# A change to a kernel

A Trainium2 kernel in raw Bass. Each change is traced through the code before it is run; then its result is given, and at the end why.

## The inputs

From the reference program:

~~~python
D_MODEL = 1024
BATCH = 1
SEQ = 512
DEPTH = 1
DEC_BATCH = 1
DEC_SEQ = 64
PAST_LEN = 256
CHUNK = 64
Q_BLOCK = 128
N_MEM = 256
FOX_HEADS = 8
FOX_HEAD_DIM = 64
FOX_WIDTH = FOX_HEADS * FOX_HEAD_DIM
MLA_HEADS = 8
MLA_NOPE_DIM = 64
MLA_ROPE_DIM = 32
MLA_V_DIM = 64
MLA_WIDTH = MLA_HEADS * MLA_V_DIM
MLA_Q_RANK = 384
MLA_KV_RANK = 256
MIX_WIDTH = FOX_WIDTH + MLA_WIDTH
MEM_HEADS = 4
MEM_HEAD_DIM = 128
MEM_WIDTH = MEM_HEADS * MEM_HEAD_DIM
D_FF = -(-8 * D_MODEL // (3 * 256)) * 256
ROPE_THETA = 10000.0
RMS_EPS = 1e-6
FORGET_BIAS_INIT = 3.0
FOX_SCALE = FOX_HEAD_DIM ** -0.5
MLA_SCALE = (MLA_NOPE_DIM + MLA_ROPE_DIM) ** -0.5
MEM_SCALE = MEM_HEAD_DIM ** -0.5
IN_SPLITS = (FOX_WIDTH, FOX_WIDTH, FOX_WIDTH, FOX_HEADS, MLA_Q_RANK, MLA_KV_RANK, MLA_ROPE_DIM)
IN_WIDTH = 3 * FOX_WIDTH + FOX_HEADS + MLA_Q_RANK + MLA_KV_RANK + MLA_ROPE_DIM
kernel_name = "hybrid_fox_mla_streaming_step"
~~~

The reference program's inputs, by name, type and shape:

~~~text
x_prompt: float32 [1, 512, 1024]
x_sample: float32 [1, 64, 1024]
mem_prompt: float32 [1, 256, 1024]
cache_fox_k: float32 [1, 1, 256, 8, 64]
cache_fox_v: float32 [1, 1, 256, 8, 64]
cache_fox_logf: float32 [1, 1, 256, 8]
cache_mla_ckv: float32 [1, 1, 256, 256]
cache_mla_kr: float32 [1, 1, 256, 32]
cache_mem_k: float32 [1, 1, 256, 4, 128]
cache_mem_v: float32 [1, 1, 256, 4, 128]
g_mix: float32 [1, 1024]
w_in: float32 [1, 1024, 2216]
b_f: float32 [1, 8]
g_cq: float32 [1, 384]
w_uq: float32 [1, 384, 768]
g_ckv: float32 [1, 256]
w_ukv: float32 [1, 256, 1024]
g_fox_out: float32 [1, 512]
g_mla_out: float32 [1, 512]
w_o: float32 [1, 1024, 1024]
g_mem_src: float32 [1, 1024]
w_mk: float32 [1, 1024, 512]
w_mv: float32 [1, 1024, 512]
g_mem: float32 [1, 1024]
w_mq: float32 [1, 1024, 512]
w_mo: float32 [1, 512, 1024]
g_ffn: float32 [1, 1024]
w_gate: float32 [1, 1024, 2816]
w_up: float32 [1, 1024, 2816]
w_down: float32 [1, 2816, 1024]
g_final: float32 [1024]
~~~

## The kernel

This version passes the check below. Parts that the changes do not touch are left out, as marked.

~~~python
from contextlib import ExitStack
import numpy as np
import concourse.bass as bass
from concourse import mybir
F32 = mybir.dt.float32
F32R = mybir.dt.float32r
BF16 = mybir.dt.bfloat16
ALU = mybir.AluOpType
ACT = mybir.ActivationFunctionType
AX = mybir.AxisListType.X
D = 1024
TP, TS = 512, 64
T = TP + TS
HT = T // 2
PAST = 256
NK = TP + PAST + TS
# ... lines 17 to 21 left out
KT = D // 128
FT = FF // 128
TT = 5
# ... lines 25 to 40 left out
Y_POOL = 2
# ... lines 42 to 59 left out
G_MIX, G_CQ, G_CKV, G_OUT, G_MEM, G_FFN, G_FIN, G_SRC, G_BF = 0, 8, 11, 13, 21, 29, 37, 45, 53
# ... lines 61 to 67 left out
def build(nc, i_, o_, cum_dram):
# ... lines 69 to 80 left out
    gains, c = place("gains", [128, 64], F32, c)
    small, c = place("small", [128, 96], F32, c)
    ones, c = place("ones", [128, 8], F32, c)
    rstd, c = place("rstd", [128, T], F32, c)
    sqbase = c
    sqacc, c = place("sqacc", [128, TT * 128], F32, c)
    tmpbase = c
    tmp2, c = place("tmp2", [128, 2, T], F32, c)
# ... lines 89 to 116 left out
    xb, _ = place("xb", [128, KT, T], F32, xbase)
# ... lines 118 to 173 left out
    hf, c2 = place("hf", [128, KT, T], F32, rbase + 4 * T * 4)
# ... lines 175 to 189 left out
    with ExitStack() as ctx:
        ps = ctx.enter_context(nc.psum_tensor("ps", [128, 8, 512], F32))
# ... lines 192 to 202 left out
        def need(eng, s, value, i=0, per=0):
            if isinstance(i, int):
                if value + per * i > 0:
                    eng.wait_ge(s, value + per * i)
            else:
                eng.wait_ge(s, i * per + value)
# ... lines 209 to 216 left out
        s_init, s_mask, s_zero = sem("s_init"), sem("s_mask"), sem("s_zero")
# ... lines 218 to 220 left out
        n_col, n_sd, n_rc, n_row, n_rs, s_rc2 = (sem("n_col"), sem("n_sd"), sem("n_rc"), sem("n_row"), sem("n_rs"),
                                                 sem("s_rc2"))
        r_x, r_sq, r_acc, r_hi, r_lo = sem("r_x"), sem("r_sq"), sem("r_acc"), sem("r_hi"), sem("r_lo")
# ... lines 224 to 252 left out
        s_gr, s_hf, s_silu, y_pool, s_hidhi, s_hidlo = (sem("s_gr"), sem("s_hf"), sem("s_silu"), sem("y_pool"), sem("s_hidhi"),
                                                     sem("s_hidlo"))
        w_load = [sem("w_load0"), sem("w_load1")]
        w_vec, w_copy, t_f, x_hf, s_dsc = sem("w_vec"), sem("w_copy"), sem("t_f"), sem("x_hf"), sem("s_dsc")
        s_y, s_yst, d_half = sem("s_y"), sem("s_yst"), sem("d_half")
        past = slice(T, NK)
# ... lines 259 to 283 left out
        x_low = slice(0, HT)
        x_high = slice(HT, T)
# ... lines 286 to 321 left out
        def low_done(eng, j, p):
            if j in W_POOL:
                reach(eng, g_lo, 4 + W_POOL[j], 3, p)
            elif p == (0, None):
# ... lines 326 to 357 left out
        def half_a(c):
            return slice(64 * (c % 2), 64 * (c % 2) + 64)
        def half_b(c):
            return slice(64 - 64 * (c % 2), 128 - 64 * (c % 2))
# ... lines 362 to 364 left out
        def _(pe):
# ... lines 366 to 370 left out
            def wide(pair, kn, w, x, first=True, last=True, k0=0, wait_k=None):
                for k in range(kn):
                    if wait_k is not None:
                        wait_k(k)
                    for half in range(2):
                        c = slice(half * HT, half * HT + HT)
# ... lines 377 to 390 left out
            pe.wait_ge(s_init, 1)
            for _ in range(WARM):
                nc.tensor.matmul(ps[0:64, 7, 0:64], sqacc[:, T:T + 64], sqacc[:, T:T + 64], start=True, stop=True)
            for b in range(4):
                for kk in range(2):
# ... lines 396 to 398 left out
                    elif k == 1 or kk == 0:
# ... lines 400 to 403 left out
                    for m, half in order:
# ... lines 405 to 408 left out
                            c = slice(half * HT, half * HT + HT)
# ... lines 410 to 418 left out
            pe.wait_ge(s_init, 1)
            pe.wait_ge(s_cqlo, 1)
            pe.wait_ge(s_cqsq, 1)
            columns(0, sqacc).then_inc(n_col, 1)
# ... lines 423 to 427 left out
            spread(rows2(0), small[:, S_RCM:S_RCM + 5], range(TT)).then_inc(n_row, 1)
# ... lines 429 to 431 left out
            pe.wait_ge(n_rs, 1)
# ... lines 433 to 436 left out
            for c in range(4):
# ... lines 438 to 446 left out
                if c == 0:
# ... lines 448 to 450 left out
                    columns(5, sqacc, at=5).then_inc(s_ccol, 1)
                elif c == 1:
# ... lines 453 to 456 left out
                elif c == 2:
# ... lines 458 to 465 left out
            def scores(s):
# ... lines 467 to 473 left out
                elif u == 0 and c >= H:
# ... lines 475 to 487 left out
                q = slice(128 * u, 128 * u + n)
                ks = slice(0, w) if u < 4 else slice(TP, NK)
# ... lines 490 to 495 left out
                if masked:
                    new = slice(w - n, w) if u < 4 else slice(0, TS)
# ... lines 498 to 500 left out
            def turn(s):
# ... lines 502 to 507 left out
                elif s % 2 == 0:
# ... lines 509 to 548 left out
            def head_part(i, bank, k0):
                b, half = B_QK + 3 + i // 2, i % 2
                c = slice(half * HT, half * HT + HT)
# ... lines 552 to 555 left out
            def filler(s):
# ... lines 557 to 568 left out
                for h, at in enumerate(UQ_AT):
                    if s in (at, at + 1):
# ... lines 571 to 573 left out
                        c = slice(half * HT, half * HT + HT)
# ... lines 575 to 594 left out
                for p, at in enumerate(RB_AT):
# ... lines 596 to 600 left out
                    elif s == at + 1:
                        mm = nc.tensor.transpose(ps[:, bank, 0:128], rb[:, 4, :, :].rearrange("p a b -> p (a b)"), ident[:, :])
                if s == FC_AT:
                    pe.wait_ge(s_oacc, 3)
                    mm = columns(bank, sqacc)
# ... lines 606 to 610 left out
                for m, at in enumerate(WO_AT):
                    if s in (at, at + 1):
# ... lines 613 to 615 left out
                        c = slice(half * HT, half * HT + HT)
# ... lines 617 to 627 left out
            for s in range(LAST):
# ... lines 629 to 641 left out
                elif s == 87:
# ... lines 643 to 645 left out
                elif s == 90:
                    pe.wait_ge(n_rc, 2)
                    spread(ps[:, 5, :], small[:, S_MRC:S_MRC + 2], range(2)).then_inc(n_row, 1)
                elif s == 91:
                    memory_keys(1)
                elif s == 93:
                    pe.wait_ge(s_oacc, 6)
                    pe.wait_ge(n_rs, 2)
                    columns(4, sqacc).then_inc(n_col, 1)
                elif s == 95:
# ... lines 656 to 659 left out
            spread(rows2(4), small[:, S_RCC:S_RCC + 5], range(TT)).then_inc(n_row, 1)
            def mixed(m):
# ... lines 662 to 665 left out
                elif m == 1:
                    pe.wait_ge(s_mkev, 2)
                elif m == 2:
                    pe.wait_ge(s_mkev, 4)
                else:
                    pe.wait_ge(r_acc, m - 3) if m > 3 else pe.wait_ge(r_sq, 1)
# ... lines 672 to 674 left out
            def memory_values(c):
                b = B_MV[c]
                pe.wait_ge(f_lo, b + 1)
                if c == 0:
                    pe.wait_ge(n_rs, 3)
# ... lines 680 to 692 left out
            def query(m, k0, k1, wait_k=None):
# ... lines 694 to 696 left out
                for k in range(k0, k1):
                    if wait_k is not None:
                        wait_k(k)
                    for half in range(2):
                        c = slice(half * HT, half * HT + HT)
# ... lines 702 to 705 left out
            pe.wait_ge(r_acc, 6)
            query(0, 0, 8, lambda k: pe.wait_ge(r_lo, k + 1))
            pe.wait_ge(r_acc, 7)
            columns(2, sqacc).then_inc(n_col, 1)
            memory_values(3)
            pe.wait_ge(n_rc, 4)
            spread(rows2(2), small[:, S_RCC:S_RCC + 5], range(TT)).then_inc(n_row, 1)
            pe.wait_ge(r_acc, 7)
            query(1, 0, 8)
            def mscores(s):
# ... lines 716 to 720 left out
                if s < 2:
                    pe.wait_ge(n_rs, 4)
                else:
                    pe.wait_ge(m_ex, s - 1)
                ks = slice(0, 256) if u < 4 else slice(256, 512)
                q = slice(128 * u, 128 * u + n)
                product(ps[0:n, 2 + s % 2, 0:256], (mqh[:, h, q], mql[:, h, q]), (kmh[:, h, ks], kml[:, h, ks]),
                        True, True).then_inc(m_qk, 1)
            def mturn(s):
# ... lines 730 to 734 left out
                elif s % 2 == 0:
# ... lines 736 to 742 left out
            def mvalues(h):
# ... lines 744 to 751 left out
                e = slice(128 * h, 128 * h + 128)
# ... lines 753 to 761 left out
            def memout(m, k0=0, k1=4):
                b, pair = B_MO + m // 2, PAIR_MO[m]
                if k0 == 0:
# ... lines 765 to 767 left out
                    elif m == 1:
                        pe.wait_ge(m_ex, 5 * MH)
                    elif m == 2:
                        pe.wait_ge(m_pta, 5 * MH // 2)
                        pe.wait_ge(m_ptv, 5 * MH // 2)
                    elif m > 3:
                        pe.wait_ge(r_x, 8 + m - 3)
                for k in range(k0, k1):
                    if m < 2:
                        pe.wait_ge(m_olo, k + 1)
                    for half in range(2):
                        c = slice(half * HT, half * HT + HT)
# ... lines 780 to 807 left out
            for c in range(4):
                pe.wait_ge(g_lo, c + 1)
                pe.wait_ge(r_x, 8 + (7, 6, 5, 8)[c])
                if c == 2:
                    pe.wait_ge(n_rs, 5)
                for k in range(KT):
                    if c == 0:
                        pe.wait_ge(r_lo, 8 + k + 1)
                    if c == 1 and k == 4:
# ... lines 817 to 820 left out
                        mm.then_inc(n_row, 1)
                    for half in range(2):
                        cc = slice(half * HT, half * HT + HT)
# ... lines 824 to 826 left out
                if c == 0:
                    pe.wait_ge(r_acc, 7 + 7)
                    pe.wait_ge(r_x, 8 + 8)
                    columns(7, sqacc, at=HT + 192).then_inc(n_col, 1)
            def seven(p):
                for j in range(7):
# ... lines 833 to 838 left out
                    elif j == 0:
                        reach(pe, w_copy, 2, 3, back(p))
                    elif j < 6:
# ... lines 842 to 856 left out
            def down_part(n, k0, k1):
# ... lines 858 to 860 left out
                for k in range(k0, k1):
# ... lines 862 to 864 left out
                    for half in range(2):
                        cc = slice(half * HT, half * HT + HT)
                        mm = product(ps[:, 4 * (m % 2) + 2 + half, 0:HT], [ffw(n, lo, DOWN_K[c], 128)[:, k, :] for lo in (0, 1)],
                                     [h_tile(t)[:, cc], hidlo[:, t, cc]], t == 0, t == FT - 1)
                if k1 == DOWN_K[c]:
                    mm.then_inc(g_used, 1)
            pe.wait_ge(w_vec, V_LAST + V_OVER[V_U3])
            for c in range(2):
                for k in range(0, DOWN_K[c], 2):
                    down_part(2 * c, k, k + 2)
                    down_part(2 * c + 1, k, k + 2)
            for n in range(4, 3 * KT - 3):
                m, c = DOWN[n]
                if m >= 2 and c == 0:
# ... lines 879 to 885 stand in the diff
                mm.then_inc(n_col, 1)
            def last_rows(half):
                pe.wait_ge(n_rc, 6 + half)
                for n in range(3):
                    at = S_LRC + 3 * half + n
                    mm = nc.tensor.transpose(ps[:, half, 96 * n:96 * n + 96], small[0:96, at:at + 1].to_broadcast([96, 128]),
                                             ident[0:96, 0:96])
                mm.then_inc(n_row, 1)
            pe.wait_ge(r_x, 16 + KT - 2)
            for half in range(2):
                cc = slice(half * HT, half * HT + HT)
                for c in range(3):
                    n, kn = 3 * (KT - 1) + c, DOWN_K[c]
                    if half == 0:
                        pe.wait_ge(g_lo, 4 + 3 * NW + n + 1)
                    for k in range(kn):
                        t = sum(DOWN_K[:c]) + k
                        mm = product(ps[:, 6 + half, 0:HT], [ffw(n, lo, kn, 128)[:, k, :] for lo in (0, 1)],
                                     [h_tile(t)[:, cc], hidlo[:, t, cc]], t == 0, t == FT - 1)
                        if half == 1 and t == 6:
                            last_columns(0)
                        elif half == 1 and t == 13:
                            last_rows(0)
                    if half == 1:
# ... lines 910 to 916 stand in the diff
                nc.tensor.matmul(ps[0:96, 5, n:n + 1], sqacc[:, at], ones[:, 0:1], start=True, stop=False)
                mm = nc.tensor.matmul(ps[0:96, 5, n:n + 1], tmp2[:, 0, at], ones[:, 0:1], start=False, stop=True)
            mm.then_inc(n_col, 1)
            last_rows(1)
            for n in range(3):
                at = S_LRC + 3 + n
                mm = nc.tensor.transpose(ps[:, 3, 96 * n:96 * n + 96], small[0:96, at:at + 1].to_broadcast([96, 128]), ident[0:96, 0:96])
            mm.then_inc(n_row, 1)
        @block.scalar
        def _(act):
            copy = ACT.Copy
            def activation(out, src, func=copy, **kw):
                return nc.scalar.activation(out, src, func, **kw)
            def split(b):
                act.wait_ge(f_load[b % 2], 16 * (b // 2 + 1))
                if b >= 3:
                    used(act, b - 3)
                n = BLOCK_COLS[b]
                activation(whi[:, b % 3, 0:n], wraw[:, b % 2, 0:n]).then_inc(f_hi, 1)
            eps = small[:, S_EPS:S_EPS + 1]
            def deviation(out, src, n):
                return activation(out, src, ACT.Sqrt, bias=eps, scale=1.0 / n)
# ... lines 939 to 941 left out
            for j in range(KT):
                c = slice(0, T)
                if j == 0:
                    act.wait_ge(z_x, 16)
                    activation(hhi[:, 0, 0:HT], xs[:, 0, 0:HT], scale=gains[:, G_MIX:G_MIX + 1]).then_inc(z_hi, 1)
                    c = slice(HT, T)
                act.wait_ge(s_x[j], 16)
                activation(hhi[:, j, c], xs[:, j, c], scale=gains[:, G_MIX + j:G_MIX + j + 1]).then_inc(s_hhi, 1)
                if j == 0:
                    act.wait_ge(f_load[0], 16)
                    activation(whi[:, 0, 384:768], wraw[:, 0, 384:768]).then_inc(f_hi, 1)
                if j in (1, 3):
                    split(1 + j // 2)
# ... lines 955 to 963 stand in the diff
            used(act, 3)
            activation(halves(cqhi[:, 1, :]), two(1), scale=gains[:, G_CQ + 1:G_CQ + 2]).then_inc(s_cqhi, 1)
            act.wait_ge(s_acc, 7)
            activation(halves(tmp2[:, 0, :]), two(1), ACT.Square).then_inc(s_cqsq, 1)
            split(5)
            act.wait_ge(n_col, 1)
            deviation(small[:, S_RCM:S_RCM + 5], ps[:, 0, 0:5], D).then_inc(n_sd, 1)
            used(act, B_CQ2)
            activation(halves(cqhi[:, 2, :]), two(3), scale=gains[:, G_CQ + 2:G_CQ + 3]).then_inc(s_cqhi, 1)
            activation(halves(tmp2[:, 1, :]), two(3), ACT.Square).then_inc(s_cqsq, 1)
            split(6)
            for j in range(2):
                used(act, B_CKV + j)
                activation(halves(ckvf[:, j, 0:T]), two((1, 3)[j])).then_inc(s_kvev, 1)
                if j == 0:
                    activation(halves(sqacc[:, 0:T]), two(1), ACT.Square).then_inc(s_kvsq, 1)
                    split(7)
                else:
                    act.wait_ge(s_cqacc, 1)
                    activation(halves(tmp2[:, 0, :]), two(3), ACT.Square).then_inc(s_kvsq, 1)
            split(8)
            split(9)
            act.wait_ge(s_lat, 1)
            activation(small[:, S_T10:S_T10 + 10], small[:, S_T10:S_T10 + 10], ACT.Sqrt, bias=eps).then_inc(s_lsd, 1)
            split(10)
            act.wait_ge(s_cv, 48)
            act.wait_ge(s_init, 2)
# ... lines 991 to 996 left out
            split(11)
# ... lines 998 to 1000 left out
            split(12)
            split(13)
# ... lines 1003 to 1024 left out
            split(14)
            key_hi(0)
            key_hi(1)
            split(15)
            def expo(s):
# ... lines 1030 to 1032 left out
                need(act, s_tr, s - 4)
# ... lines 1034 to 1048 left out
            def high(j):
                act.wait_ge(s_fev, nth(RB_AT[j] + 1) + 1)
                activation(hhi[:, j, :], out_of(j), scale=gains[:, G_OUT + j:G_OUT + j + 1]).then_inc(s_ohi, 1)
                if j == 0:
                    act.wait_ge(x_qlo, H)
                    act.wait_ge(x_qdup, H)
                    activation(sqacc[:, 0:T], out_of(j), ACT.Square).then_inc(s_osq, 1)
                elif j == 4:
                    act.wait_ge(s_fdone, nth(FC_AT) + 1)
                    activation(sqacc[:, 0:T], out_of(j), ACT.Square).then_inc(s_osq, 1)
                else:
# ... lines 1060 to 1063 left out
                    need(act, s_oacc, j - 2 if j < 4 else j - 3)
                    activation(tmp2[:, j % 2, :], out_of(j), ACT.Square).then_inc(s_osq, 1)
# ... lines 1066 to 1070 left out
            for s in range(LAST + 1):
# ... lines 1072 to 1098 left out
                if s in SPLIT_AT:
                    split(SPLIT_AT[s])
# ... lines 1101 to 1111 left out
                if s in (70, 71):
                    k = 4 * (s - 70)
                    act.wait_ge(s_qk, 70)
                    activation(msq[:, k:k + 4, :].rearrange("p a b -> p (a b)"), memf[:, k:k + 4, :].rearrange("p a b -> p (a b)"),
                               ACT.Square).then_inc(s_mmact, 1)
                if 74 <= s < 82:
                    k = s - 74
                    activation(memh[:, k, :], memf[:, k, :], scale=gains[:, G_SRC + k:G_SRC + k + 1]).then_inc(s_mmact, 1)
# ... lines 1120 to 1123 left out
            split(33)
            split(34)
            memory_key_hi(0)
            memory_key_hi(1)
            for m in range(8):
                act.wait_ge(r_x, m + 1)
                if m == 0:
                    activation(sqacc[:, 0:T], xa[:, 0, :], ACT.Square).then_inc(r_sq, 1)
                else:
                    need(act, r_acc, m - 2)
                    activation(two(PAIR_WOM[m]), halves(xa[:, m, :]), ACT.Square).then_inc(r_sq, 1)
                if m < 4:
                    activation(hhi[:, m, :], xa[:, m, :], scale=gains[:, G_MEM + m:G_MEM + m + 1]).then_inc(r_hi, 1)
                if m == 1:
                    split(35)
                    split(36)
                    memory_key_hi(2)
                elif m == 3:
                    split(37)
                    split(38)
                    memory_key_hi(3)
                elif m == 5:
                    split(39)
                    split(40)
            used(act, B_WOM[3])
            for m in range(4, 8):
                activation(hhi[:, m, :], xa[:, m, :], scale=gains[:, G_MEM + m:G_MEM + m + 1]).then_inc(r_hi, 1)
            split(41)
            split(42)
            act.wait_ge(n_col, 4)
            deviation(small[:, S_COL:S_COL + 5], ps[:, 2, 0:5], D).then_inc(n_sd, 1)
            split(43)
# ... lines 1156 to 1158 left out
            for t in range(2):
                activation(vmf[:, t, :], ps[:, 4 + t, :], scale=small[:, S_MRC + t:S_MRC + t + 1]).then_inc(s_mvev, 1)
            split(44)
            act.wait_ge(s_mqev, 2)
            activation(mqh[:, 1, :], mqf[:, 1, :]).then_inc(s_mqhi, 1)
            for s in range(5 * MH + 5):
# ... lines 1165 to 1171 left out
                if s < 5 * MH:
                    n = tok(u)
                    act.wait_ge(m_mx, s + 1)
                    need(act, m_tr, s - 4)
                    at = S_SUM + 10 * (h % 2) + 2 * u
                    activation(mprobs[0:n, u, :], ps[0:n, 2 + s % 2, 0:256], ACT.Exp,
                               bias=small[0:n, S_NMAX + u:S_NMAX + u + 1], accum_out=small[0:n, at:at + 1]).then_inc(m_ex, 1)
                if s in (1, 6, 21):
                    split(45 + s // 6 - s // 12)
                if s in (7, 12):
                    m = 2 + s // 12
                    act.wait_ge(s_mqev, m + 1)
                    activation(mqh[:, m, :], mqf[:, m, :]).then_inc(s_mqhi, 1)
                if s in (9, 14, 19, 24):
                    h = s // 5 - 1
                    act.wait_ge(m_pv, h + 1)
                    activation(mohi[:, h, :], rows2(6)).then_inc(m_ohi, 1)
# ... lines 1189 to 1194 stand in the diff
                    activation(sqacc[:, 0:T], xb[:, 0, :], ACT.Square).then_inc(r_sq, 1)
                else:
                    need(act, r_acc, 7 + m - 2)
                    activation(tmp2[:, m % 2, :], xb[:, m, :], ACT.Square).then_inc(r_sq, 1)
                activation(hhi[:, m, :], xb[:, m, :], scale=gains[:, G_FFN + m:G_FFN + m + 1]).then_inc(r_hi, 1)
# ... lines 1200 to 1217 stand in the diff
            def op_high(j, p):
                raw = w_raw(p)
                if p == (0, None):
                    act.wait_ge(g_used, (1, 1, 2, 2, 3, 3, 4)[j])
                else:
                    reach(act, g_used, 4 + j + 1, 7, back(p))
                if j in (0, 1, 5):
                    act.wait_ge(w_load[p[0] % 2], 32 * (p[0] // 2 + 1)) if p[1] is None else \
                        act.wait_ge(w_load[p[0] % 2], p[1] * 32 + 32 * (p[0] // 2 + 1))
                    src = raw[:, 1, 512:1024] if j == 5 else raw[:, 0, 512 * j:512 * j + 512]
                else:
                    n = W_SUM[j]
# ... lines 1230 to 1247 left out
            def gate_silu(q):
# ... lines 1249 to 1252 left out
                activation(tmp2[:, 0, :], tmp2[:, 0, :], ACT.Silu).then_inc(w_copy, 2 if q[1] is None else 1)
            def early_silu(t):
                act.wait_ge(s_gr, t + 1)
                activation(tmp2[:, 0, :], tmp2[:, 0, :], ACT.Silu).then_inc(s_silu, 1)
# ... lines 1257 to 1308 left out
                hid_high(t)
            down_part(3)
            for t in range(12, 21):
                hid_high(t)
            act.wait_ge(w_vec, V_LAST + 9)
            hid_high(21)
            for m in range(KT):
                for c in range(3):
                    n = 3 * m + c + 4
                    if n < KT * len(DOWN_K):
                        down_part(n)
                if m == KT - 2:
# ... lines 1321 to 1332 stand in the diff
                           bias=small[0:96, S_EPS:S_EPS + 1], scale=1.0 / D).then_inc(n_sd, 1)
            act.wait_ge(n_row, 8)
            activation(pp[:, 0, :], ps[:, 3, 0:HT]).then_inc(n_rs, 1)
        @block.vector
        def _(dve):
            v = nc.vector
            def gain(g, j):
                return gains[:, g + j:g + j + 1]
            v.memset(ones[:, :], 1.0)
            v.memset(small[:, 1:96], 1.0)
            v.memset(sqacc[:, T:TT * 128], 1.0)
            v.memset(sq2[:, T:TT * 128], 1.0)
            v.memset(probs[0:TS, P_AT[4] + 320:P_AT[4] + 384], 0.0)
            v.memset(small[:, S_EPS:S_EPS + 1], EPS).then_inc(s_init, 1)
            def add_square(j):
                dve.wait_ge(s_sq, j + 1)
                need(dve, s_acc, j - 1)
                v.tensor_tensor(sqacc[:, 0:T], sqacc[:, 0:T], tmp2[:, j % 2, :], ALU.add).then_inc(s_acc, 1)
# ... lines 1351 to 1356 left out
            for j in range(KT):
                c = slice(0 if j else HT, T)
# ... lines 1359 to 1364 left out
            v.memset(vst[64:128, 6, :], 0.0).then_inc(s_init, 1)
# ... lines 1366 to 1370 left out
            def cq_add(j):
                dve.wait_ge(s_cqsq, j + 1)
                need(dve, s_cqacc, j - 1)
                v.tensor_tensor(sq2[:, 0:T], sq2[:, 0:T], tmp2[:, j - 1, :], ALU.add).then_inc(s_cqacc, 1)
# ... lines 1375 to 1387 left out
            dve.wait_ge(n_row, 1)
            v.tensor_copy(rstd[:, :], rows2(0)).then_inc(n_rs, 1)
            dve.wait_ge(n_rs, 1)
            ta, tb = vst[64:96, 0:2, 0:HT], vst[64:96, 2:4, 0:HT]
            za, zb = tabk[0:8, :], ncum[:, 0:T]
            v.tensor_tensor(halves(za), two(2)[0:8], halves(rstd[0:8, :]), ALU.mult).then_inc(s_f, 1)
            v.tensor_tensor(tabk[64:128, :], tabk[64:128, :], rstd[64:128, :], ALU.mult).then_inc(s_kr, 1)
            dve.wait_ge(s_f, 1)
            v.tensor_scalar(za, za, gains[0:8, G_BF:G_BF + 1], None, ALU.add).then_inc(s_kr, 1)
# ... lines 1397 to 1407 left out
            v.tensor_tensor(sqacc[:, 0:T], sqacc[:, 0:T], tmp2[:, 0, :], ALU.add).then_inc(s_kvacc, 1)
# ... lines 1409 to 1428 left out
            v.tensor_tensor_scan(ncum[:, 0:TP], one.to_broadcast([8, TP]), lfk[:, 0:TP], 0.0, ALU.mult, ALU.subtract)\
                .then_inc(s_ncum, 1)
            dve.wait_ge(s_ncum, 1)
            v.tensor_tensor_scan(ncum[:, TP:T], one.to_broadcast([8, TS]), lfk[:, TP:T], ncum[:, NK - 1:NK],
# ... lines 1433 to 1470 left out
            for i in range(3):
                p, pair = i // 2, PAIR_QK[i]
                used(dve, B_QK + i)
                if i % 2 == 0:
# ... lines 1475 to 1477 left out
                    v.scalar_tensor_tensor(halves(qt[:, :]), two(pair), FOX_SCALE, halves(rstd[:, :]), ALU.mult, ALU.mult)\
# ... lines 1479 to 1482 left out
                else:
                    v.tensor_tensor(halves(kt[:, 0:T]), two(pair), halves(rstd[:, :]), ALU.mult).then_inc(s_qkev, 1)
# ... lines 1485 to 1491 left out
            def maxima(s):
# ... lines 1493 to 1495 left out
                need(dve, s_ex, s - 4)
# ... lines 1497 to 1510 left out
            def evicted(s):
# ... lines 1512 to 1514 left out
                if s in QK_AT:
                    i = QK_AT.index(s)
                    p, c = (i + 6) // 4, slice(i % 2 * HT, i % 2 * HT + HT)
                    if i % 4 >= 2:
                        dve.wait_ge(x_qlo, 2 * p)
                        dve.wait_ge(x_qdup, 2 * p)
                        v.scalar_tensor_tensor(qt[:, c], ps[:, bank, 0:HT], FOX_SCALE, rstd[:, c], ALU.mult, ALU.mult)\
                            .then_inc(s_fev, 1)
                    else:
# ... lines 1524 to 1526 left out
                        v.tensor_tensor(kt[:, c], ps[:, bank, 0:HT], rstd[:, c], ALU.mult).then_inc(s_fev, 1)
                for h, at in enumerate(UQ_AT):
                    if s in (at, at + 1):
# ... lines 1530 to 1532 left out
                        c = slice(half * HT, half * HT + HT)
# ... lines 1534 to 1550 left out
                for p, at in enumerate(RB_AT):
                    if s in (at, at + 1):
                        c = slice(0, TP) if s == at else slice(TP, T)
# ... lines 1554 to 1558 left out
                if s in (FR_AT, FR_AT + 1):
                    c = slice(0, TP) if s == FR_AT else slice(TP, T)
                    v.tensor_copy(rstd[:, c], ps[:, bank, 0:c.stop - c.start]).then_inc(s_fev, 1)
                for m, at in enumerate(WO_AT):
                    if s in (at, at + 1):
                        half = s - at
                        c = slice(half * HT, half * HT + HT)
# ... lines 1566 to 1569 left out
                        v.tensor_tensor(evt[:, c], ps[:, bank, 0:HT], rstd[:, c], ALU.mult).then_inc(s_fev, 1)
# ... lines 1571 to 1580 left out
            for s in range(LAST + 1):
# ... lines 1582 to 1589 left out
                if s % 10 == 0 and 10 <= s <= 80:
                    p = s // 10 - 1
                    dve.wait_ge(s_ex, 10 * p + 10)
                    need(dve, s_rb, p - 1)
# ... lines 1594 to 1613 left out
                if s == 91:
                    dve.wait_ge(n_row, 2)
                    v.tensor_copy(rmem[:, :], ps[:, 5, 0:NM]).then_inc(n_rs, 1)
                if s in (92, 93):
                    dve.wait_ge(n_rs, 2)
# ... lines 1619 to 1622 left out
                if s in (72, 73, 76):
# ... lines 1624 to 1626 left out
                    need(dve, s_mmacc, k)
# ... lines 1628 to 1633 left out
            dve.wait_ge(n_row, 3)
            dve.wait_ge(s_xa1, 16)
            v.tensor_copy(rstd[:, :], rows2(4)).then_inc(n_rs, 1)
            memory_key(2)
            dve.wait_ge(n_rs, 3)
# ... lines 1639 to 1642 left out
            def square_sum(m, at, count, source=None):
                dve.wait_ge(r_sq, at + m + 1)
                need(dve, r_acc, count + m - 1)
                v.tensor_tensor(halves(sqacc[:, 0:T]), halves(sqacc[:, 0:T]), source or halves(tmp2[:, m % 2, :]), ALU.add)\
                    .then_inc(r_acc, 1)
            for m in range(8):
# ... lines 1649 to 1652 left out
                if m > 0:
                    dve.wait_ge(r_x, m)
                v.tensor_tensor(two(PAIR_WOM[m]), two(PAIR_WOM[m]), halves(rstd[:, :]), ALU.mult).then_inc(s_wmt, 1)
                dve.wait_ge(s_wmt, m + 1)
                v.tensor_tensor(halves(xa[:, m, :]), halves(xa[:, m, :]), two(PAIR_WOM[m]), ALU.add).then_inc(r_x, 1)
# ... lines 1658 to 1661 left out
                if m >= 2:
                    square_sum(m - 1, 0, 0, two(PAIR_WOM[m - 1]))
            square_sum(7, 0, 0, two(PAIR_WOM[7]))
            for m in range(4, 8):
                low2(m)
            def norm_rows(nth_, bank):
                dve.wait_ge(n_sd, nth_)
                v.reciprocal(small[:, S_RCC:S_RCC + 5], small[:, S_COL:S_COL + 5]).then_inc(n_rc, 1)
                dve.wait_ge(n_row, nth_)
                v.tensor_copy(rstd[:, :], rows2(bank)).then_inc(n_rs, 1)
                dve.wait_ge(n_rs, nth_)
            norm_rows(4, 2)
            def query(h):
                used(dve, B_MQ[h])
                v.scalar_tensor_tensor(halves(mqf[:, h, :]), two(PAIR_MQ[h]), MEM_SCALE, halves(rstd[:, :]), ALU.mult, ALU.mult)\
# ... lines 1677 to 1683 left out
            for s in range(5 * MH + 6):
                h, u = s // 5, s % 5
                if s < 5 * MH:
                    n = tok(u)
                    dve.wait_ge(m_qk, s + 1)
                    need(dve, m_ex, s - 4)
# ... lines 1690 to 1711 left out
                    h = s // 5 - 2
                    dve.wait_ge(m_ohi, h + 1)
                    v.tensor_tensor(molo[:, h, :], rows2(6), f(mohi[:, h, :]), ALU.subtract).then_inc(m_olo, 1)
            def low3(m):
                dve.wait_ge(r_hi, 8 + m + 1)
                v.scalar_tensor_tensor(hlo[:, m, :], xb[:, m, :], gain(G_FFN, m), f(hhi[:, m, :]),
                                       ALU.mult, ALU.subtract).then_inc(r_lo, 1)
            for m in range(8):
                if m % 2:
                    used(dve, B_MO + m // 2)
                else:
                    dve.wait_ge(s_gdone, 7 + m // 2)
# ... lines 1724 to 1732 stand in the diff
                if n in (2, 4):
                    dve.wait_ge(t_f, n - 1 if n == 2 else 2)
                v.tensor_tensor(tf[:, n - 1, :, :], a, b, ALU.subtract).then_inc(t_f, 1)
            def t_rest(n):
                dve.wait_ge(r_hi, 16 + n + 1)
                v.tensor_tensor(t_lo[n], tf[:, T_OF[n] - 1, :, :], f(t_hi[n]), ALU.subtract).then_inc(r_lo, 1)
            gt, ut = tmp2[:, 0, :], tmp2[:, 1, :]
            def early_gate(t):
                dve.wait_ge(g_used, 2 * t + 1)
                v.tensor_tensor(halves(gt), two(2 * t), halves(rstd[:, :]), ALU.mult).then_inc(s_gr, 1)
            def early_hidden(t):
                dve.wait_ge(g_used, 2 * t + 2)
# ... lines 1745 to 1757 left out
                    a21 = p_a21
                v.tensor_tensor(first_sum(p), a21, a22, ALU.add).then_inc(w_vec, 1)
                sums_done(dve, 0, p)
                v.tensor_tensor(ss[:, 1, :], first_sum(p), a11, ALU.subtract).then_inc(w_vec, 1)
                sums_done(dve, 1, p)
                v.tensor_tensor(ss[:, 2, :], a12, ss[:, 1, :], ALU.subtract).then_inc(w_vec, 1)
                v.tensor_tensor(ss[:, 3, :], a11, a21, ALU.subtract).then_inc(w_vec, 1)
            def op_rest(j, p):
                reach(dve, g_hi, 4 + j + 1, 7, p)
                src = first_sum(p) if j == 4 else ss[:, W_SUM[j], :]
                v.tensor_tensor(w_operand(1, j), src, f(w_operand(0, j)), ALU.subtract).then_inc(w_vec, 1)
            first = (0, None)
# ... lines 1770 to 1778 stand in the diff
            t_sum(1, hf[:, 0:4, x_high], hf[:, 0:4, x_low])
            t_sum(2, hf[:, 4:8, x_high], tf[:, 0, :, :])
            t_sum(3, hf[:, 4:8, x_high], hf[:, 0:4, x_high])
            t_sum(4, hf[:, 4:8, x_low], tf[:, 1, :, :])
            op_rest(2, first)
            t_rest(0)
            op_rest(3, first)
            t_rest(1)
            early_gate(1)
            t_rest(2)
            op_rest(4, first)
# ... lines 1790 to 1796 stand in the diff
                else:
                    reach(dve, w_vec, V_0 - V_N + step, V_N, p)
            def gate_low(p, q):
                reach(dve, w_copy, 2, 3, q)
                reach(dve, g_used, 4 + 2, 7, q)
                reach(dve, w_vec, V_0 - V_N, V_N, p)
                v.tensor_tensor(gt[:, x_low], ps[:, 1, 0:HT], pp[:, 0, :], ALU.add).then_inc(w_vec, 1)
            def second(p, q):
                reach(dve, g_used, 4 + 3, 7, q)
                v.tensor_tensor(pp[:, 1, :], ps[:, 2, 0:HT], pp[:, 0, :], ALU.add).then_inc(w_vec, 1)
            def third(p, q):
                reach(dve, g_used, 4 + 4, 7, q)
# ... lines 1809 to 1821 left out
            def hidden(p, q):
# ... lines 1823 to 1826 left out
                v.tensor_tensor(gt, gt, rstd[:, :], ALU.mult).then_inc(w_vec, 1)
# ... lines 1828 to 1856 left out
            third(over, last)
            hid_rest(2)
            up_high(over, last)
            hid_rest(3)
            up_low(over, last)
            hidden(over, last)
            for t in range(5, FT):
                hid_rest(t)
            def residual(m, count, cols, src, scale):
                v.tensor_tensor(scale(ut[:, cols]), src, scale(rstd[:, cols]), ALU.mult).then_inc(s_dsc, 1)
                dve.wait_ge(s_dsc, count + 1)
                v.tensor_tensor(xb[:, m, cols], xb[:, m, cols], ut[:, cols], ALU.add).then_inc(r_x, 1)
# ... lines 1869 to 1881 stand in the diff
                    .then_inc(n_rc, 1)
            def outputs(half, tiles):
                cc = slice(half * HT, half * HT + HT)
                dve.wait_ge(n_row, 6 + half)
                for j in tiles:
                    v.scalar_tensor_tensor(xb[:, j, cc], xb[:, j, cc], gain(G_FIN, j), ps[:, half, 0:HT], ALU.mult, ALU.mult)\
                        .then_inc(s_y, 1)
            dve.wait_ge(d_half, 1)
            residual(KT - 1, KT - 1, x_low, ps[:, 6, 0:HT], lambda a: a)
            squares(KT - 1, x_low)
            reciprocals(0)
            outputs(0, range(4))
# ... lines 1894 to 1897 left out
            outputs(1, range(Y_POOL, 8))
        @block.gpsimd
        def _(pool):
# ... lines 1901 to 1935 left out
            def key_lo(c):
# ... lines 1937 to 1939 left out
                elif c in (0, 2):
# ... lines 1941 to 1956 left out
            for s in range(LAST + 1):
# ... lines 1958 to 1987 left out
                if s - 1 in HIGH_AT and s not in (HIGH_AT[0] + 1, HIGH_AT[4] + 1):
                    j = HIGH_AT.index(s - 1)
                    pool.wait_ge(s_osq, j + 1)
                    need(pool, s_oacc, j - 1 if j < 4 else j - 2)
                    g.tensor_tensor(sqacc[:, 0:T], sqacc[:, 0:T], tmp2[:, j % 2, :], ALU.add).then_inc(s_oacc, 1)
# ... lines 1993 to 1998 left out
                rest(b)
            memory_key_lo(0)
            memory_key_lo(1)
            rest(39)
            rest(40)
            memory_key_lo(2)
            memory_key_lo(3)
            rest(41)
            rest(42)
            for b in range(43, 49):
                rest(b)
            def remainder(c):
# ... lines 2011 to 2030 stand in the diff
                src = raw[:, 1, 512:1024] if j == 5 else raw[:, 0, 512 * j:512 * j + 512]
                g.tensor_tensor(w_operand(1, j), src, f(w_operand(0, j)), ALU.subtract).then_inc(g_lo, 1)
            def step(p):
                for j in W_POOL:
                    op_low(j, p)
            step((0, None))
            with pool.Fori(0, NW // 2 - 1) as i:
                for e in range(2):
                    step((1 + e, i))
            step((NW - 1, None))
            for n in range(KT * len(DOWN_K)):
                w = DOWN_W[n]
# ... lines 2043 to 2045 left out
            for j in range(Y_POOL):
                pool.wait_ge(r_sq, 16 + j + 1)
                g.tensor_scalar(xb[:, j, x_high], xb[:, j, x_high], gains[:, G_FIN + j:G_FIN + j + 1], None, ALU.mult).then_inc(y_pool, 1)
            pool.wait_ge(n_rs, 6)
            pool.wait_ge(y_pool, Y_POOL)
            for j in range(Y_POOL):
                g.tensor_tensor(xb[:, j, x_high], xb[:, j, x_high], pp[:, 0, :], ALU.mult).then_inc(y_pool, 1)
        @block.sync
        def _(sp):
            def load(b):
                need(sp, f_lo, b - 1)
# ... lines 2057 to 2062 left out
            sp.dma_start(gains[:, :], i_["consts"][:, C_GAIN:C_GAIN + 64]).then_inc(s_gain, 16)
# ... lines 2064 to 2080 left out
            sp.wait_ge(s_init, 2)
# ... lines 2082 to 2093 left out
            sp.dma_start(o_["kr"], krf[64:96, 0:T]).then_inc(s_out, 16)
# ... lines 2095 to 2097 left out
            sp.dma_start(o_["logf"], lfk[:, 0:T]).then_inc(s_out, 16)
            sp.wait_ge(s_kvn, 2)
            sp.dma_start(o_["ckv"].rearrange("p (k n) -> p k n", k=2), ckvf[:, :, 0:T]).then_inc(s_kvst, 16)
# ... lines 2101 to 2104 left out
            sp.dma_start(o_["fox_v"].rearrange("p (k n) -> p k n", k=TT)[:, 0:4, :], vst[:, 0:4, :]).then_inc(s_vst, 16)
            sp.dma_start(o_["fox_v"].rearrange("p (k n) -> p k n", k=TT)[0:TS, 4, :], vst[0:TS, 4, :]).then_inc(s_vst, 16)
# ... lines 2107 to 2114 left out
            def new_keys(p, ready, count):
                sp.wait_ge(ready, count)
                sp.dma_start(o_["fox_k"][:, T * p:T * p + T], kt[:, 0:T]).then_inc(s_kst[p], 16)
# ... lines 2118 to 2166 left out
            sp.dma_start(o_["mem_k"].rearrange("p (k n) -> p k n", k=MH), kmf[:, :, 0:NM]).then_inc(s_mkst, 16)
# ... lines 2168 to 2170 left out
            sp.dma_start(o_["mem_v"].rearrange("p (k n) -> p k n", k=2), vmf[:, 0:2, :]).then_inc(s_mvst, 16)
# ... lines 2172 to 2189 left out
            sp.wait_ge(r_x, 8 + 8)
            pair_load((0, None))
            sp.wait_ge(g_lo, 4)
            pair_load((1, None))
            with sp.Fori(0, NW // 2 - 1) as i:
                for e in range(2):
                    reach(sp, g_lo, 4 + 3, 3, (e, i))
                    pair_load((2 + e, i))
            cut = 0
            for n in range(KT * len(DOWN_K)):
                w = DOWN_W[n]
                if n in (0, 2):
                    sp.wait_ge(g_lo, 4 + 3 * (NW - 1 + n // 2))
                elif n >= 4:
                    sp.wait_ge(g_lo, 4 + 3 * NW + n - 3)
# ... lines 2205 to 2221 stand in the diff
                sp.wait_ge(s_kst[p], 16)
# ... lines 2223 to 2229 stand in the diff
    c[:, C_ID:C_ID + 128] = np.eye(128, dtype=np.float32)
    c[:, C_MASK:C_MASK + 128] = np.where(r[None, :] <= r[:, None], 0.0, MASKED)
    c[:, C_MASK + 128:C_MASK + 256] = np.where(r[None, :] // 64 <= r[:, None] // 64, 0.0, MASKED)
    half = RD // 2
    inv = np.float32(10000.0) ** (-np.arange(half, dtype=np.float32) / np.float32(half))
    pos = np.concatenate([np.arange(TP), PAST + np.arange(TS)]).astype(np.float32)
    ang = pos[:, None] * inv[None, :]
    cos, sin = np.cos(ang).astype(np.float32), np.sin(ang).astype(np.float32)
    both = np.concatenate([cos, cos, -sin, sin], 1).T
    c[0:64, C_TABQ:C_TABQ + T] = np.float32(MLA_SCALE)
    c[64:128, C_TABQ:C_TABQ + T] = both * np.float32(MLA_SCALE)
    c[64:128, C_TABK:C_TABK + T] = both
# ... lines 2242 to 2280 left out
def answers(get):
    def tokens(a, k):
        return np.ascontiguousarray(a.reshape(128, k, T).transpose(2, 1, 0).reshape(T, k * 128))
    def split(a, *tail):
        return a[0:TP].reshape((1, 1, TP) + tail), a[TP:T].reshape((1, 1, TS) + tail)
    y = tokens(get("y"), KT)
    pk, sk = split(tokens(get("fox_k"), 4), H, HD)
    v = get("fox_v").reshape(128, TT, 512).transpose(1, 0, 2).reshape(TT * 128, 512)
    pv, sv = split(v, H, HD)
    pf, sf = split(np.ascontiguousarray(get("logf").T), H)
    pc, sc = split(tokens(get("ckv"), 2), KVR)
    pr, sr = split(np.ascontiguousarray(get("kr").T), RD)
    mk = get("mem_k").reshape(128, MH, NM).transpose(2, 1, 0).reshape(1, 1, NM, MH, MD)
    mv = get("mem_v").reshape(128, 2, 512).transpose(1, 0, 2).reshape(1, 1, NM, MH, MD)
    return (y[0:TP].reshape(1, TP, D), y[TP:T].reshape(1, TS, D), pk, pv, pf, pc, pr, mk, mv, sk, sv, sf, sc, sr)
def layout(x_prompt, x_sample, mem_prompt, cache_fox_k, cache_fox_v, cache_fox_logf, cache_mla_ckv, cache_mla_kr,
# ... lines 2297 to 2301 left out
    for at, gain in ((G_MIX, g_mix), (G_CQ, g_cq), (G_CKV, g_ckv), (G_OUT, g_fox_out), (G_OUT + 4, g_mla_out), (G_MEM, g_mem),
                     (G_FFN, g_ffn), (G_FIN, g_final), (G_SRC, g_mem_src)):
# ... lines 2304 to 2306 left out
    x = np.concatenate([flat2(x_prompt, TP), flat2(x_sample, TS)], 0)
# ... lines 2308 to 2324 left out
OUTS = dict(y=(128, KT * T), fox_k=(128, 4 * T), fox_v=(128, TT * 512), logf=(H, T), ckv=(128, 2 * T), kr=(RD, T),
            mem_k=(128, MH * NM), mem_v=(128, 2 * 512))
def kernel(x_prompt, x_sample, mem_prompt, cache_fox_k, cache_fox_v, cache_fox_logf, cache_mla_ckv, cache_mla_kr,
# ... lines 2328 to 2336 left out
    o_ = {k: nc.dram_tensor("out_" + k, shape, F32, kind="ExternalOutput").ap() for k, shape in OUTS.items()}
    cum = nc.dram_tensor("gate_sums", (H, 3, NK), F32, kind="Internal").ap()
    build(nc, i_, o_, cum)
    r = run_bass_kernel_spmd(nc, [ins], core_ids=[0]).results[0]
    return answers(lambda k: r["out_" + k])
~~~

## The check

Each version is built for the chip and then run in the instruction-level simulator with its race detector on. The run must end, and the outputs must be finite and agree with the reference within bounds. A version can fail by a data race, a semaphore race, a deadlock, NaN or inf, wrong values, a read of memory that it has not written, or a refusal by the build. The simulator fills memory that was never written with NaN and refuses most reads of bytes that still belong to an earlier tile.

## Change 1, to the kernel above

~~~diff
--- before.py
+++ after.py
@@ -879,7 +879,7 @@
                     pe.wait_ge(r_x, 16 + m - 1)
                 down_part(n, 0, DOWN_K[c])
             def last_columns(half):
-                pe.wait_ge(r_acc, 14 + 8 + half)
+                pe.wait_ge(r_acc, 13 + 8 + half)
                 for n in range(3):
                     at = half * HT + 96 * n
                     mm = nc.tensor.matmul(ps[0:96, 4 + half, n:n + 1], sqacc[:, at:at + 96], ones[:, 0:1], start=True, stop=True)
@@ -910,7 +910,7 @@
                         mm.then_inc(g_used, 1)
                 if half == 0:
                     mm.then_inc(d_half, 1)
-            pe.wait_ge(r_acc, 14 + 7)
+            pe.wait_ge(r_acc, 13 + 7)
             pe.wait_ge(r_sq, 16 + KT + 1)
             for n in range(3):
                 at = slice(HT + 96 * n, HT + 96 * n + 96)
@@ -955,9 +955,8 @@
             for j in range(KT):
                 need(act, s_acc, j - 2)
                 activation(tmp2[:, j % 2, :] if j else sqacc[:, 0:T], xs[:, j, :], ACT.Square).then_inc(s_sq, 1)
-                if j == 2:
-                    split(3)
-            split(4)
+                if j in (2, 4):
+                    split(3 + j // 4)
             act.wait_ge(s_gdone, 2)
             activation(halves(cqhi[:, 0, :]), two(0), scale=gains[:, G_CQ:G_CQ + 1]).then_inc(s_cqhi, 1)
             activation(halves(sq2[:, 0:T]), two(0), ACT.Square).then_inc(s_cqsq, 1)
@@ -1189,6 +1188,8 @@
             def part(c):
                 act.wait_ge(g_load[c % 2], 16 * (c // 2 + 1))
                 activation(ffw(c, 0, 1, WB)[:, 0, :], wraw[:, c % 2, :]).then_inc(g_hi, 1)
+            def gained(m):
+                activation(hf[:, m, :], xb[:, m, :], scale=gains[:, G_FFN + m:G_FFN + m + 1]).then_inc(x_hf, 1)
             for m in range(8):
                 act.wait_ge(r_x, 8 + m + 1)
                 if m == 0:
@@ -1200,18 +1201,28 @@
                 if m == 1:
                     split(48)
                 elif m == 2:
+                    for n in range(3):
+                        gained(n)
                     act.wait_ge(s_out, 32)
                     part(0)
                 elif m == 4:
                     used(act, 46)
                     part(1)
+                elif m == 5:
+                    for n in range(3, 6):
+                        gained(n)
                 elif m == 6:
                     used(act, 47)
                     part(2)
+            gained(6)
+            gained(7)
             used(act, 48)
             part(3)
             act.wait_ge(n_col, 5)
             deviation(small[:, S_COL:S_COL + 5], ps[:, 7, HT + 192:HT + 197], D).then_inc(n_sd, 1)
+            act.wait_ge(n_row, 5)
+            activation(rstd[:, 0:TP].rearrange("p (a b) -> p a b", a=4), ps[:, 4:8, HT:HT + 128])
+            activation(rstd[:, TP:T], ps[:, 7, HT + 128:HT + 192]).then_inc(n_rs, 1)
             def t_high(n):
                 act.wait_ge(t_f, T_OF[n])
                 activation(t_hi[n], tf[:, T_OF[n] - 1, :, :]).then_inc(r_hi, 1)
@@ -1321,12 +1332,13 @@
                     activation(small[0:96, S_LSD:S_LSD + 1], small[0:96, S_EPS:S_EPS + 1], ACT.Sqrt)
                 if m < KT - 1:
                     act.wait_ge(r_x, 16 + m + 1)
-                    need(act, r_acc, 14 + m)
-                    activation(tmp2[:, 0, :], xb[:, m, :], ACT.Square).then_inc(r_sq, 1)
+                    if m > 1:
+                        act.wait_ge(r_acc, 13 + m)
+                    activation(tmp2[:, 0, :] if m else sqacc[:, 0:T], xb[:, m, :], ACT.Square).then_inc(r_sq, 1)
             for half in range(2):
                 cc = slice(half * HT, half * HT + HT)
                 act.wait_ge(r_x, 16 + KT + half)
-                act.wait_ge(r_acc, 14 + KT - 1)
+                act.wait_ge(r_acc, 13 + KT - 1)
                 activation(tmp2[:, 0, cc], xb[:, KT - 1, cc], ACT.Square).then_inc(r_sq, 1)
                 act.wait_ge(n_col, 6 + half)
                 activation(small[0:96, S_LSD + 3 * half:S_LSD + 3 * half + 3], ps[0:96, 4 + half, 0:3], ACT.Sqrt,
@@ -1724,9 +1736,10 @@
                 v.tensor_tensor(halves(xb[:, m, :]), two(PAIR_MO[m]), halves(xa[:, m, :]), ALU.add).then_inc(r_x, 1)
                 if m >= 1:
                     low3(m - 1)
-                if m >= 2:
+                if 2 <= m < 7:
                     square_sum(m - 1, 8, 7)
             low3(7)
+            square_sum(6, 8, 7)
             square_sum(7, 8, 7)
             def t_sum(n, a, b):
                 dve.wait_ge(x_hf, KT)
@@ -1770,9 +1783,6 @@
             dve.wait_ge(n_sd, 5)
             v.reciprocal(small[:, S_RCC:S_RCC + 5], small[:, S_COL:S_COL + 5]).then_inc(n_rc, 1)
             weight_sums(first)
-            dve.wait_ge(n_row, 5)
-            v.tensor_copy(rstd[:, 0:TP].rearrange("p (a b) -> p a b", a=4), ps[:, 4:8, HT:HT + 128])
-            v.tensor_copy(rstd[:, TP:T], ps[:, 7, HT + 128:HT + 192]).then_inc(n_rs, 1)
             dve.wait_ge(n_rs, 5)
             early_gate(0)
             early_hidden(0)
@@ -1790,7 +1800,6 @@
             early_hidden(1)
             t_rest(3)
             op_rest(6, first)
-            v.memset(sqacc[:, 0:T], 0.0).then_inc(s_init, 1)
             def own(p, step):
                 if p == (NW, None):
                     dve.wait_ge(w_vec, V_LAST + V_OVER[step])
@@ -1869,13 +1878,15 @@
             def squares(count, cols):
                 dve.wait_ge(r_x, 16 + count + 1)
                 dve.wait_ge(r_sq, 16 + count + 1)
-                dve.wait_ge(s_init, 3)
-                need(dve, r_acc, 14 + count)
+                dve.wait_ge(r_acc, 13 + count)
                 v.tensor_tensor(sqacc[:, cols], sqacc[:, cols], tmp2[:, 0, cols], ALU.add).then_inc(r_acc, 1)
             for m in range(KT - 1):
                 dve.wait_ge(g_used, 4 + 7 * NW + (5 + m if m < 2 else 3 * m + 3))
                 residual(m, m, slice(0, T), two(2 * (m % 2) + 1), halves)
-                squares(m, slice(0, T))
+                if m:
+                    squares(m, slice(0, T))
+                else:
+                    dve.wait_ge(r_x, 16 + 1)
             def reciprocals(half):
                 dve.wait_ge(n_sd, 6 + half)
                 v.reciprocal(small[0:96, S_LRC + 3 * half:S_LRC + 3 * half + 3], small[0:96, S_LSD + 3 * half:S_LSD + 3 * half + 3])\
@@ -2011,20 +2022,8 @@
                 pool.wait_ge(g_hi, c + 1)
                 g.tensor_tensor(ffw(c, 1, 1, WB)[:, 0, :], wraw[:, c % 2, :], f(ffw(c, 0, 1, WB)[:, 0, :]), ALU.subtract)\
                     .then_inc(g_lo, 1)
-            def gained(m):
-                pool.wait_ge(r_x, 8 + m + 1)
-                g.tensor_scalar(hf[:, m, :], xb[:, m, :], gains[:, G_FFN + m:G_FFN + m + 1], None, ALU.mult).then_inc(x_hf, 1)
-            for m in range(3):
-                gained(m)
-            remainder(0)
-            gained(3)
-            gained(4)
-            remainder(1)
-            gained(5)
-            gained(6)
-            remainder(2)
-            gained(7)
-            remainder(3)
+            for c in range(4):
+                remainder(c)
             def op_low(j, p):
                 raw = w_raw(p)
                 reach(pool, g_hi, 4 + j + 1, 7, p)
@@ -2205,17 +2204,18 @@
                 sp.dma_start((wraw2, wraw)[n % 4 // 2][:, n % 2, 0:w], i_["w_down"][:, cut:cut + w])\
                     .then_inc((w_load[0], g_load[0], w_load[1], g_load[1])[n % 4], 16)
                 cut += w
+            y_tiles = o_["y"].rearrange("p (k n) -> p k n", k=KT)
             def y_store(j, at):
                 sp.dma_start(o_["y"][:, T * j + at:T * j + at + HT], xb[:, j, at:at + HT]).then_inc(s_yst, 16)
             for j in range(KT):
                 sp.wait_ge(s_y, j + 1)
                 y_store(j, 0)
-            for j in (2, 3, 4, 0, 5, 6, 1, 7):
+            for j in (2, 4, 0, 6):
                 if j < Y_POOL:
-                    sp.wait_ge(y_pool, Y_POOL + j + 1)
-                else:
-                    sp.wait_ge(s_y, KT + j - Y_POOL + 1)
-                y_store(j, HT)
+                    sp.wait_ge(y_pool, Y_POOL + j + 2)
+                else:
+                    sp.wait_ge(s_y, KT + j - Y_POOL + 2)
+                sp.dma_start(y_tiles[:, j:j + 2, HT:T], xb[:, j:j + 2, HT:T]).then_inc(s_yst, 16)
             sp.wait_ge(s_kvst, 16)
             sp.wait_ge(s_vst, 32)
             for p in range(4):
@@ -2223,7 +2223,7 @@
             sp.wait_ge(s_mkst, 16)
             sp.wait_ge(s_mvst, 16)
             sp.wait_ge(s_out, 32)
-            sp.wait_ge(s_yst, 32 * KT)
+            sp.wait_ge(s_yst, 16 * (KT + KT // 2))
 def constants():
     c = np.zeros((128, C_END), np.float32)
     r = np.arange(128)
~~~

### Trace

1. The hunks, in order.
- H1: PE `last_columns` waits `r_acc >= 21 + half`, was 22 + half.
- H2: PE wait before the high-half columns is `r_acc >= 20`, was 21.
- H3: ACT `split` calls in the first squares loop: `split(3 + j // 4)` at j = 2, 4; the trailing `split(4)` goes.
- H4/H5: `gained(m)` (writes `hf`, increments `x_hf`) moves to ACT; the `rstd` copy from `ps[:, 4:8]` (`n_row` 5, `n_rs` 5) moves to ACT.
- H6: final squares: m = 0 writes `sqacc` directly; `r_acc` waits fall by one.
- H7: DVE `square_sum(6, 8, 7)` moves behind `low3(7)`.
- H8: DVE `rstd` copy removed.
- H9: `memset(sqacc)` and its `s_init` increment removed.
- H10: `squares` loses the `s_init` wait, waits `r_acc >= 13 + count`, is skipped for m = 0.
- H11: Pool `gained` removed.
- H12/H13: high-half `y` stores paired; the final `s_yst` count is 16·12.

2. H3. j = 2 gives `split(3 + 0) = split(3)`, j = 4 gives `split(3 + 1) = split(4)`. Both blocks are still split, in order. `split(4)` waits on `f_load[0] >= 48` and `used(act, 1)`, now ahead of squares 5 to 7. `used` is left out. The PE's first loop has no printed wait on `s_acc` or `s_sq`. No cycle shows.

3. `r_acc` recount. The first loop adds m = 1..7 (7), the second m = 1..7 (14). New final phase: `squares(1..6)` give 15..20, `squares(7, x_low)` gives 21, and a high-half add, if lines 1894 to 1897 hold one, gives 22. `squares(count)` waits `13 + count`: count 1 waits 14 (met), count 2 waits 15 (the add of m = 1), count 7 waits 20 (the add of m = 6). `last_columns(0)` waits 21, the low add. H2 waits 20, all full-width adds, and takes `tmp2[:, 0, at]` after `r_sq >= 25`, the high square of tile 7. The counts agree.

4. H6 on ACT. m = 0 writes `sqacc[:, 0:T]` after `r_x >= 17`. The last reader is `columns(7, sqacc, ...)`, which gives `n_col` 5, and ACT earlier ran `act.wait_ge(n_col, 5)`; the PE had waited `r_acc >= 14` before it. m = 1 writes `tmp2[:, 0, :]` with no `r_acc` wait; the old waits there were 14 + m. It waits `r_x >= 18`, far behind the last `gt` reads, and `act.wait_ge(w_vec, V_LAST + 9)` and `hid_high(21)` precede it. m = 2 waits 15, the add that read `tmp2[:, 0]` for m = 1; m = 6 waits 19. The halves wait `13 + 7 = 20`. `squares(1)` waits `r_sq >= 18`, which covers squares 17 (into `sqacc`) and 18, so `sqacc` is written before its first add, and the memset is not needed. The `else: dve.wait_ge(r_x, 17)` keeps `residual(1)` from overwriting `ut` before the add of `residual(0)` ends.

5. `gained` on ACT, inputs. At m = 2 ACT has waited `r_x >= 11`, covering `xb[:, 0..2]`; at m = 5, 14, covering 3..5; after the loop, 16. Eight increments of `x_hf` remain, and `t_sum` waits `x_hf >= KT`. A Copy with a `[128, 1]` scale from SBUF to SBUF is the form already used for `hhi`. The write to `hf[:, 0]` now follows `r_x >= 11` instead of 9, and every other tile is written at an equal or higher count, so as far as `r_x` orders whatever shared those bytes, it is at least as well ordered. `weight_sums` waits are left out. `remainder(c)` keeps its `g_hi` wait.

6. H7. Does the later `square_sum(6)` block anyone? ACT's square for m = 7 waits `r_acc >= 7 + 7 - 2 = 12`, the add of m = 5, issued at DVE trip m = 6. `low3(7)` needs `r_hi >= 16`, given right after that square. `square_sum(6)` then reads `tmp2[:, 0]`, `square_sum(7)` waits 13 and reads `tmp2[:, 1]`. No cycle, no overwritten slot.

7. The moved `rstd` copy, liveness. ACT now waits `n_row >= 5` after `deviation` (`n_sd` 5). DVE answers with the reciprocal (`n_rc` 5) at once; the PE gives `n_row` 5 at `c == 1 and k == 4`, needing `g_lo >= 2`, which `part(1)` supplied earlier. Earlier `rstd` readers on DVE are the `query(h)` calls, behind `s_mqev` waits that ACT has passed. This part closes.

8. The moved `rstd` copy, PSUM banks. It reads `ps[:, 4:8, HT:HT + 128]` and `ps[:, 7, HT + 128:HT + 192]` on all 128 partitions, columns 288 upward. The PE waits `n_rs >= 5` at `c == 2`. With `two(2 * t)` in `early_gate` being banks 0-1 for t = 0 by the `4 * (m % 2) + 2` pattern of `down_part` (pair p = banks 2p, 2p + 1), c = 0 and 1 write banks 0 to 3 and c = 2, 3 write banks 4 to 7 after the copy. The PE side is ordered. Do other engines touch banks 4 to 7 meanwhile? The Trainium skill, "PSUM — Partial Sum Buffer", states that two engines on one bank and quadrant collide, reads against reads and disjoint columns included. DVE's last earlier reads are `two(PAIR_MO[m])`, ending at `r_x` 16, which ACT waited for at m = 7. DVE's next PSUM read, `early_gate(0)`, stands behind `dve.wait_ge(n_rs, 5)`, which is kept. ACT's own `deviation` read of bank 7 is ordered before the PE's write through `n_sd`, `n_rc`, `n_row`. No overlap.

9. Two activations, one increment. Only the second copy increments `n_rs`. They write disjoint columns of `rstd`. The same skill page states that the ScalarE queue is strict FIFO; the first copy has no increment of its own and is covered only through that order, as `n_rs` 5 fires on the later instruction. The DVE readers of `rstd[:, 0:TP]` wait on that count. Shapes: `[128, 4, 128]` against `[128, 4, 128]`, and `[128, 64]` against `[128, 64]`.

10. Removed waits. `dve.wait_ge(n_row, 5)` is implied by `n_rs >= 5`. The third `s_init` increment goes with its only printed waiter; other printed waits ask for 1 or 2. Pool's `r_x` waits go with `gained`; `op_low` on Pool reads `raw` and operands behind `g_hi`. `t_high` on ACT now runs after the copy; it waits on `t_f`, which DVE gives after `n_rs` 5, so the order matches.

11. H12. `s_y`: `outputs(0)` gives 1..8, `outputs(1, range(2, 8))` gives 9..14. j = 2 waits 8 + 0 + 2 = 10 (tiles 2, 3); j = 4 waits 12 (4, 5); j = 6 waits 14 (6, 7); j = 0 waits `y_pool >= 4`, both final Pool multiplies. Both sides are `[128, 2, 288]`. Stores: 8 + 4 = 12, 12·16 = 192 = `16 * (KT + KT // 2)`, the full total, so the wait is unambiguous.

12. Weighing. Every lowered count lands on the increment it needs, `sqacc` is written before it is read, and the store total matches. The riskiest new access is ACT's read of banks 4 to 7 with its write of `rstd`, closed by `act.wait_ge(n_row, 5)` before it and by `pe.wait_ge(n_rs, 5)` and `dve.wait_ge(n_rs, 5)` after it. A smaller risk is the unwaited `tmp2[:, 0]` write at m = 1, behind `r_x >= 18`. The version is expected to pass.

Verdict before the run: it passes the check (chance of passing: 80 in 100).

### Result

The version passed the check.

## Why change 1 passed

A near version deadlocked:

~~~text
DeadlockException: Deadlock detected!
simulate(): machine quiescent with 5 timeline(s) still parked — deadlock:
  The program has branches, so an instruction said to be still to come may never run.
  Core 0: SP is stuck at I-9198 (UnconditionalBranch): s_yst (Sem253) is 192 and must be >= 256. Everything found on this core that adds to it has run; SP I-9183 (DMACopy, kernel.py:2218) is the last in program order.
  Core 0: PE is stuck at I-9202 (EventSemaphore, just after kernel.py:923): barrier_Pool_Activation_PE_DVE_SP_release (Sem97) is 0 and must be >= 1. PL I-9209 (EventSemaphore) would add 4, but comes 1 instruction after I-9208, where PL is stuck.
[cut]
~~~

From that version to this one:

~~~diff
--- before.py
+++ after.py
@@ -2224,5 +2224,5 @@
             sp.wait_ge(s_mvst, 16)
             sp.wait_ge(s_out, 32)
-            sp.wait_ge(s_yst, 32 * KT)
+            sp.wait_ge(s_yst, 16 * (KT + KT // 2))
 def constants():
     c = np.zeros((128, C_END), np.float32)
~~~

The change holds because each recounted wait matches the increments that now exist. The most fragile count is the last wait on SP. The low halves still go out through `y_store(j, 0)`, eight DMAs. The high halves now go out in pairs, `for j in (2, 4, 0, 6)`, four DMAs of `xb[:, j:j + 2, HT:T]`. Each adds 16 to `s_yst`, so the total is 12·16 = 192, and `sp.wait_ge(s_yst, 16 * (KT + KT // 2))` asks for exactly 192.

The near version differs only in that line. It kept `32 * KT` = 256, the total of the sixteen single stores of the kernel before the change, where that count was reached. Its message reads "s_yst (Sem253) is 192 and must be >= 256. Everything found on this core that adds to it has run". SP stops there, and PE is left at the barrier semaphore.

The rule comes from the code and the message: a wait cannot ask for more than the increments issued. The wait also has to be the full total: the Trainium skill, "DMA: Bandwidth & Descriptors", states that with several DMAs in flight on one semaphore a partial count can be met before a given DMA has landed. A value below 192 was not run.

The trace in hindsight. The forecast was right. Step 11 decided it: 8 + 4 = 12 stores, 192, the value that the near version's message prints for `s_yst`; steps 3 and 4 recounted `r_acc` (14, then 15..20, 21) correctly. One clause of step 7 is false as written: `part(1)` increments `g_hi`, and `g_lo` reaches 2 through `remainder(1)` on Pool, which waits on that `g_hi` count; the step's conclusion stands. Step 2 rested on left-out lines (`used`, the waits of the PE's first loop), step 5 on the unseen users of `hf`'s bytes, and step 8 on `two()` and the banks of the `c` loop, inferred from `down_part`. The pass settles these, and the `tmp2[:, 0, :]` write at m = 1, for the simulator's race detector only; the single `n_rs` increment behind two ACT copies was not run on a chip.

To carry over. When stores that share one completion semaphore are merged into fewer DMAs, recount the DMAs times 16 and check that the final wait equals that total. When an add leaves an accumulation chain, recount every wait on its counter on all engines.
